# A change to a kernel

A Trainium2 kernel in raw Bass. Each change is traced through the code before it is run; then its result is given, and at the end why.

## The inputs

From the reference program:

~~~python
D_MODEL = 2048
BATCH = 1
SEQ = 256
DEPTH = 2
N_META = 16
GRID_W = 64
EPS = 1e-6
NA_HEADS = 8
NA_DIM = 128
NA_WIDTH = NA_HEADS * NA_DIM
WIN_H = 8
WIN_W = 16
NA_QB = 16
NA_KSPAN = NA_QB + WIN_W
ML_HEADS = 4
ML_QK = 128
ML_V = 256
ML_QK_WIDTH = ML_HEADS * ML_QK
ML_WIDTH = ML_HEADS * ML_V
ML_CHUNK = 64
MIX_WIDTH = NA_WIDTH + ML_WIDTH
EVEN_SIZES = (NA_WIDTH, NA_WIDTH, NA_WIDTH, ML_QK_WIDTH, ML_QK_WIDTH, ML_WIDTH, ML_WIDTH, 4 * ML_HEADS)
EVEN_IN = 3 * NA_WIDTH + 2 * ML_QK_WIDTH + 2 * ML_WIDTH + 4 * ML_HEADS
GLA_HEADS = 4
GLA_DK = 256
GLA_DV = 512
GLA_KW = GLA_HEADS * GLA_DK
GLA_VW = GLA_HEADS * GLA_DV
GLA_RANK = 16
GLA_TAU = 16.0
GLA_CHUNK = 64
ODD_SIZES = (GLA_KW, GLA_KW, GLA_VW, GLA_VW, GLA_RANK, GLA_RANK)
ODD_IN = 2 * GLA_KW + 2 * GLA_VW + 2 * GLA_RANK
D_FF = 5632
CONV_W = 3
N_EVEN = (DEPTH + 1) // 2
N_ODD = DEPTH // 2
kernel_name = 'hybrid_natten_mlstm_gla_encoder'
_drawn_inputs = setup_inputs
def setup_inputs(seed: int = 0) -> dict:
    key = jax.random.key(seed)
    ks = jax.random.split(key, 24)
    nrm = lambda kk, shape, scale: jax.random.normal(kk, shape, jnp.float32) * scale
    gain = lambda kk, shape: 1.0 + nrm(kk, shape, 0.02)
    f_bias = jnp.linspace(3.0, 6.0, ML_HEADS, dtype=jnp.float32)
    zeros_h = jnp.zeros((ML_HEADS,), jnp.float32)
    gate_offset = jnp.concatenate([zeros_h, f_bias, zeros_h, f_bias])
    return {
        'x': nrm(ks[0], (BATCH, SEQ, D_MODEL), 1.0),
        'meta_tokens': nrm(ks[1], (N_META, D_MODEL), 1.0),
        'norm_mix': gain(ks[2], (DEPTH, D_MODEL)),
        'norm_ffn': gain(ks[3], (DEPTH, D_MODEL)),
        'ab_w_in': nrm(ks[4], (N_EVEN, D_MODEL, EVEN_IN), D_MODEL ** -0.5),
        'ab_gate_bias': nrm(ks[5], (N_EVEN, 4 * ML_HEADS), 0.01) + gate_offset,
        'ab_q_gain': gain(ks[6], (N_EVEN, NA_DIM)),
        'ab_k_gain': gain(ks[7], (N_EVEN, NA_DIM)),
        'ab_rel_bias': nrm(ks[8], (N_EVEN, NA_HEADS, 2 * WIN_H - 1, 2 * WIN_W - 1), 0.02),
        'ab_ml_gain': gain(ks[9], (N_EVEN, ML_WIDTH)),
        'ab_w_out': nrm(ks[10], (N_EVEN, MIX_WIDTH, D_MODEL), MIX_WIDTH ** -0.5),
        'c_w_in': nrm(ks[11], (N_ODD, D_MODEL, ODD_IN), D_MODEL ** -0.5),
        'c_gate_up': nrm(ks[12], (N_ODD, 2, GLA_RANK, GLA_KW), GLA_RANK ** -0.5),
        'c_gate_bias': nrm(ks[13], (N_ODD, 2, GLA_KW), 0.1),
        'c_head_gain': gain(ks[14], (N_ODD, GLA_VW)),
        'c_w_out': nrm(ks[15], (N_ODD, GLA_VW, D_MODEL), GLA_VW ** -0.5),
        'ffn_w_up': nrm(ks[16], (DEPTH, D_MODEL, 2 * D_FF), D_MODEL ** -0.5),
        'ffn_conv_w': nrm(ks[17], (DEPTH, CONV_W, 2 * D_FF), CONV_W ** -0.5),
        'ffn_conv_b': nrm(ks[18], (DEPTH, 2 * D_FF), 0.01),
        'ffn_w_down': nrm(ks[19], (DEPTH, D_FF, D_MODEL), D_FF ** -0.5),
    }
def setup_inputs(seed=0):
    import zlib
    import numpy as np
    out = dict(_drawn_inputs(seed))
    spreads = {}
    factors = {'ab_q_gain': 8.0,
     'ab_k_gain': 8.0,
     'ab_rel_bias': 49.058,
     'ab_ml_gain': 5.2,
     'c_gate_bias': 2.868,
     'c_head_gain': 19.691,
     'ffn_conv_b': 5.145,
     'norm_ffn': 4.345}
    for name, (base, spread) in spreads.items():
        noise = np.random.default_rng([zlib.crc32(name.encode()), seed]).standard_normal(out[name].shape)
        drawn = base * np.exp(spread * noise) if base else spread * noise
        out[name] = __import__('jax').numpy.asarray(drawn.astype(out[name].dtype))
    for name, factor in factors.items():
        out[name] = (out[name] * factor).astype(out[name].dtype)
    return out
~~~

## The kernel

This version passes the check below. Parts that the changes do not touch are left out, as marked.

~~~python
import numpy as np
import concourse.bass as bass
from concourse import mybir
from contextlib import ExitStack
F32 = mybir.dt.float32
F32R = mybir.dt.float32r
BF16 = mybir.dt.bfloat16
U16 = mybir.dt.uint16
ALU = mybir.AluOpType
ACT = mybir.ActivationFunctionType
AX = mybir.AxisListType
P = 128
D = 2048
KT = D // P
SEQ, META = 256, 16
# ... lines 16 to 19 left out
GRID_W, WIN_W, WIN_H, ROWS = 64, 16, 8, SEQ // 64
# ... lines 21 to 55 left out
def build(nc, x, meta_tokens, norm_mix, norm_ffn, ab_w_in, ab_gate_bias, ab_q_gain, ab_k_gain,
# ... lines 57 to 93 left out
    for g, before in zip(gemms[1:], gemms):
# ... lines 95 to 99 left out
    with ctx:
# ... lines 101 to 109 left out
        act_hi = sb("act_hi", [P, KT, 2, T // 2], F32R)
        act_lo = sb("act_lo", [P, KT, 2, T // 2], F32R)
        raw = sb("raw", [P, 4, 4 * 256])
        w_hi = sb("w_hi", [P, 4, 4 * 256], F32R)
        w_lo = sb("w_lo", [P, 4, 4 * 256], F32R)
        ident = sb("ident", [P, P])
# ... lines 116 to 128 left out
        TB = T * 4
# ... lines 130 to 133 left out
        M = zone + 48 * TB + 3 * D * 4
# ... lines 135 to 189 left out
        kc = sb("kc", [P, 2, 2, T], at=M + 14 * TB)
# ... lines 191 to 199 left out
        tok_m = sb("tok_m", [P, 2, P], at=zone + 16 * TB)
        meta_g = sb("meta_g", [P, KT, META], at=zone + 24 * TB)
# ... lines 202 to 204 left out
        stage = sb("stage", [P, 9, P], at=M)
        ostage = sb("ostage", [P, 2, D], at=zone + 48 * TB)
        ostage_b = sb("ostage_b", [P, 256], at=zone + 48 * TB + 2 * D * 4)
        ps = ctx.enter_context(nc.psum_tensor("ps", [P, 8, 512], F32))
        pm = [ps[:, 4 + b, :] for b in range(4)]
        names = {}
        def S(name):
            if name not in names:
# ... lines 213 to 220 stand in the diff
            last_used last_added out_last sel_copied row_high row_split gup_high gup_split tail_rhigh tail_rsplit v_low ml_ptlow na_ptlow gl_ah gl_al
            nm_scores nm_max nm_exp nm_norm nm_ptdone nm_ptcopied
            pads ml_forget ml_input ml_c ml_cbk ml_ln ml_nm ml_en ml_cols ml_colc ml_cb ml_scores ml_x_done ml_w_done ml_pn ml_used
            ml_ptdone ml_ptcopied ml_pv ml_stored ml_normed ml_made po_sq po_sum po_ss po_rt po_gate
            gu_mm gu_x gu_neg gu_ln gu_min b_done gl_kc gl_km gl_up gl_g gl_cp gl_pv gl_stored
            lmask_done qv_mask_done out_done out_evac out_sent sel_done""".split()
        for n in all_sems:
            S(n)
        def bcast(ap, n, at=1):
            dims = [list(v) for v in ap.ap]
            dims.insert(at, [0, n])
            return bass.AP(ap.tensor, ap.offset, dims)
        def parted(ap):
            dims = [list(v) for v in ap.ap]
            step, n = dims.pop()
            return bass.AP(ap.tensor, ap.offset, dims + [[step, 2], [2 * step, n // 2]])
        def strided(ap, dims):
            return bass.AP(ap.tensor, ap.offset, [list(ap.ap[0])] + dims)
# ... lines 239 to 254 left out
        def total_of(ap, l, right):
# ... lines 256 to 262 left out
            return bass.AP(v.tensor, v.offset, dims)
# ... lines 264 to 268 left out
        def merged(hd, i):
            return kc[:, merges.index((hd, i)) % 2, :, :] if (hd, i) in merges else left_of(hd, "k")
        def woven(hd, j, t0, n, H):
# ... lines 272 to 274 left out
            return bass.AP(proj_all, x0, dims if H == 1 else dims + [[1, H]])
# ... lines 276 to 290 left out
        def before(t, table):
            return sum((len(v) if isinstance(v, tuple) else 1) for q, v in table.items() if q < t)
        NORM_V = [V_MIX, V_FFN, V_MIX + KT, V_FFN + KT]
        NORM_READY = [0, 32, 48, 80]
        NORM_EARLY = [0, 8, 12, 8]
# ... lines 296 to 304 stand in the diff
        ROW_LO = 32
        EVEN_VT = {17: ((0, 0), (1, 1)), 18: ((2, 0), (3, 1)), 28: ((4, 1),), 29: ((5, 1),), 30: ((6, 1),), 31: ((7, 1),),
                   78: ((8, 0), (9, 1)), 87: ((10, 3),), 88: ((11, 3),), 89: ((12, 3),), 95: ((13, 3),), 97: ((14, 3),), 99: ((15, 3),)}
        CB0 = 10
        MIX0, UNIT, PER_HEAD = 15, 3, 9
# ... lines 310 to 327 left out
        def closing(g, i, grp):
            return g["name"] == "down12" and isinstance(i, int) and i == g["iters"] - 1 and grp == 1
# ... lines 330 to 336 left out
        def _(sp):
            def fetch(g, i, s, wait=True):
                n = g["w"].shape[1]
                grp, c = s // g["gs"], s % g["gs"]
                kc = g["ks"][c]
                if wait:
                    sp.wait_ge(S("split_done"), (i + g["it0"]) * 8 + (s - 3))
                row = (g["row0"] + sum(g["ks"][:c])) * P
                if g["evac"] == "conv":
                    off, step = g["col0"] + grp * D_FF, 256
                else:
                    off, step = g["col0"] + grp * 256, g["ng"] * 256
                src = bass.AP(g["w"].tensor, g["w"].offset + row * n + off + i * step,
# ... lines 350 to 367 stand in the diff
            for v, n in ((norm_ffn, 32), (ab_ml_gain, 8), (c_head_gain, 16), (ab_q_gain, 1), (ab_k_gain, 1), (c_gate_bias, 16)):
                sp.dma_start(stage[at:at + n, 8, :], bass.AP(v.tensor, v.offset, [[P, n], [1, P]])).then_inc(S("param_in"), 16)
                at += n
            for s in range(4, 8):
                fetch(gemms[0], 0, s)
                if s >= 6:
                    for m in range(4 * (s - 6), 4 * (s - 5)):
                        layer, tap = m // 4, m % 4
                        v = ffn_conv_w[layer, tap] if tap < 3 else ffn_conv_b[layer]
                        sp.dma_start(stage[0:2 * FT, m, :], v.rearrange("(m p) -> m p", p=P)).then_inc(S("conv_in"), 16)
            for g in gemms:
                with sp.Fori(1 if g["it0"] == 0 else 0, g["iters"]) as i:
                    for s in range(8):
                        fetch(g, i, s)
            for n, (b, c0, cn) in enumerate(OUT_PARTS[:9]):
                sp.wait_ge(S("out_evac"), n + 1)
                sp.dma_start(out[0, b * P:(b + 1) * P, c0:c0 + cn], ostage[:, b, c0:c0 + cn]).then_inc(S("out_sent"), 16)
            sp.wait_ge(S("out_sent"), 16 * 10)
        @block.gpsimd
        def _(pool):
            chain = Chain(pool, S("pool_chain"))
            g_ = nc.gpsimd
            chain.link(g_.memset(ident[:, :], 0.0))
            g_.affine_select(out=ident[:, :], in_=ident[:, :], compare_op=ALU.not_equal, fill=1.0, base=0,
                             pattern=[[-1, P]], channel_multiplier=1).then_inc(S("const_done"), 1)
            pool.wait_ge(S("act_ready"), KT)
# ... lines 394 to 401 left out
            pool.wait_ge(S("par_evac"), 2)
# ... lines 403 to 411 left out
            def v_low(n, v):
                pool.wait_ge(S("vt_copied"), n + 1)
                c = VT_COL[n]
                g_.tensor_tensor(v_r[32:32 + META, c:c + P], v[:, n % 2, :], v_r[0:META, c:c + P].bitcast(F32),
                                 ALU.subtract).then_inc(S("v_low"), 1)
                pool.wait_ge(S("v_low"), n + 1)
            for t in range(QK_FIRST):
# ... lines 419 to 421 left out
                if hd is not None:
                    pool.wait_ge(S("ml_ptcopied"), 3 * hd + 3)
                    g_.tensor_tensor(ml_ptr[64:64 + META, :], ml_raw[:, :], ml_ptr[0:META, :].bitcast(F32),
                                     ALU.subtract).then_inc(S("ml_ptlow"), 1)
# ... lines 426 to 453 left out
            for t in range(META0, EVEN_TICKS):
# ... lines 455 to 458 left out
                if t in WEIGH_AT:
# ... lines 460 to 463 left out
                    g_.tensor_tensor(pt_r[64:64 + META, hd % 2, :], pt_raw[:, hd % 2, :], pt_r[0:META, hd % 2, :].bitcast(F32),
                                     ALU.subtract).then_inc(S("na_ptlow"), 1)
# ... lines 466 to 486 left out
            g_.tensor_scalar(qv_mask[:, 2:4], ident[0:META, META - 2:META], 2.0, None, ALU.mult)
            g_.tensor_copy(qv_mask[:, 4:5], ident[0:META, META - 1:META])
            g_.tensor_copy(qv_mask[:, 5:6], ident[0:META, META - 2:META - 1]).then_inc(S("qv_mask_done"), 1)
            for t in range(GL_TICKS):
                for n in GL_VT.get(t - 1, ()):
                    v_low(16 + n, vm)
                if t in AT_SPLIT:
                    hd = AT_SPLIT[t]
                    pool.wait_ge(S("gl_ah"), hd + 1)
                    g_.tensor_tensor(at_r[64:64 + META, Q0:T], at_m[0:META, hd % 2, Q0:T], at_r[0:META, Q0:T].bitcast(F32),
                                     ALU.subtract).then_inc(S("gl_al"), 1)
# ... lines 498 to 502 left out
                a, b = bc[:, 0, 2 * hd:2 * hd + 2, Q0:T], bc[:, 1, 2 * hd:2 * hd + 2, Q0:T]
                chain.link(g_.tensor_tensor(a, a, b, ALU.add))
                g_.tensor_tensor(a[:, 0, :], a[:, 0, :], a[:, 1, :], ALU.add).then_inc(S("po_sum"), 1)
        @block.scalar
# ... lines 507 to 513 stand in the diff
                              [[w.shape[1], P], [w.shape[1] * P, KT], [1, n]])).then_inc(S(arrived), 16)
            def load_more(q):
                if q == 0:
                    act.dma_start(gate_b[:, :], ab_gate_bias.rearrange("a g -> g a")).then_inc(S("tail_in"), 16)
                    load_tail(ab_w_in[0], AB_COLS, GATES, 0, "tail_in")
                elif q == 4:
                    load_tail(c_w_in[0], C_COLS, LRS, GATES, "c_tail_in")
            def hi(g, it, s):
                n = it + g["it0"]
                kc = g["ks"][s % g["gs"]]
                act.wait_ge(landed[s % 4], n * 32 + 16 * (s // 4 + 1))
                act.wait_ge(S("used"), n * 8 + (s - 3))
                A(w_hi[:, s % 4, 0:kc * 256], raw[:, s % 4, 0:kc * 256], ACT.Copy).then_inc(S("hi_done"), 1)
            def evac(g, i, grp, part=None):
# ... lines 528 to 531 left out
                if part != 2:
                    if grp == 0 and not (isinstance(c, int) and c == 0):
                        act.wait_ge(S("mid_done"), c * 2)
                    act.wait_ge(S("u_ready"), c * 2 + (grp + 1))
                    for m in range(2):
                        mt = i * 2 + (grp * FT + g["f0"] + m)
                        ins = A(acc[:, grp, m, o0:T], un[:, grp, m, o0:T], ACT.Identity,
                                bias=conv[:, g["layer"], 3, bass.ds(mt, 1)], scale=conv[:, g["layer"], 1, bass.ds(mt, 1)])
                    ins.then_inc(S("conv_mid"), 1)
                if grp == 1 and part != 1:
                    act.wait_ge(S("gates_done"), c + 1)
                    A(sg[:, :, o0:T], acc[:, 0, :, o0:T], ACT.Silu).then_inc(S("silu_done"), 1)
# ... lines 544 to 575 left out
            def norm_high(n, k):
                v0 = NORM_V[n]
                if n:
                    act.wait_ge(S("bank_free"), 2 + G[NORM_BEFORE[n]]["gr0"] + k // 2 + 1)
                A(act_hi[:, k, :, :], parted(h[:, k, :]), ACT.Copy, scale=vec[:, v0 + k:v0 + k + 1]).then_inc(S("x_hi"), 1)
            def square(q):
                A(sq[:, 4 * q:4 * q + 4, :], h[:, 4 * q:4 * q + 4, :], ACT.Square).then_inc(S("sq_ready"), 1)
            def square_tokens(b):
# ... lines 584 to 586 left out
                A(squared[:, b, :], tok[:, b, :], ACT.Square, accum_out=ssq[:, b:b + 1]).then_inc(S("ssq_ready"), 1)
# ... lines 588 to 596 left out
            def norm(n):
                g = G[NORM_BEFORE[n]]
                act.wait_ge(S("used"), 8 * (g["it0"] + g["iters"]))
                for k in range(NORM_EARLY[n], KT):
                    norm_high(n, k)
            def norm_side(n):
                for q in range(2 if n in SOON else 0, 4):
                    if n == 2 and q == 2:
                        act.wait_ge(S("gup_in"), 1)
                        for j in range(2):
                            act.dma_start(gup[RANK * j:RANK * (j + 1), j, :], c_gate_up[0, j]).then_inc(S("gup_in"), 16)
# ... lines 608 to 618 left out
                if n in (0, 2):
                    o, w = (0, GATES) if n == 0 else (GATES, LRS)
                    if n == 0:
                        act.wait_ge(S("tail_in"), 32)
                    else:
                        act.wait_ge(S("c_tail_in"), 16)
# ... lines 625 to 627 left out
                if n == 2:
                    act.wait_ge(S("gup_in"), 33)
# ... lines 630 to 649 left out
                if n == 0:
                    yield
                    act.wait_ge(S("par_done"), 2)
# ... lines 653 to 655 left out
                    A(vec[:, V_FFN:V_N], pm[3][:, 264 + V_FFN:264 + V_N], ACT.Copy).then_inc(S("par_evac"), 1)
# ... lines 657 to 668 left out
            def load_bias(n):
# ... lines 670 to 672 left out
                for rr in range(2):
                    r = 2 * qt + 1 - rr
                    dst = bias[64 * rr:64 * rr + 64, n % 4, META:T].rearrange("p (r c) -> p r c", r=ROWS)
                    off = ab_rel_bias.offset + hd * 15 * 31 + (WIN_H - 1 - r) * 31 + (WIN_W - 1) - (GRID_W - 1)
                    act.dma_start(dst, bass.AP(ab_rel_bias.tensor, off, [[1, GRID_W], [31, ROWS], [1, GRID_W]])).then_inc(S(f"bias_in{n % 4}"), 16)
            def even():
                M_ = ML_HEADS
                for t in range(EVEN_TICKS):
                    for n, b in EVEN_VT.get(t - 1, ()):
                        vt_copy(n, b)
                    if t == 1:
                        act.wait_ge(S("tail_evac"), 1)
                        act.wait_ge(S("pads"), 2)
                        for j in (1, 3, 0, 2):
                            dst = row_f[:, j // 2, :] if j % 2 else row_c[0:M_, j // 2, :]
                            act.dma_start(dst, tail[4 * j:4 * j + 4, :]).then_inc(S("ml_forget" if j % 2 else "ml_input"), 16)
# ... lines 689 to 729 left out
                    if hd is not None:
                        act.wait_ge(S("ml_pv"), hd + 1)
                        A(y_ml[:, 2 * hd:2 * hd + 2, :], ps[:, 4:6, 0:T], ACT.Copy).then_inc(S("ml_stored"), 1)
# ... lines 733 to 742 left out
                    if t in SIGMOID:
                        hd = SIGMOID[t]
                        act.wait_ge(S("bank_free"), 2 + G["na_in"]["gr0"])
# ... lines 746 to 758 left out
                    if t in QK_AT:
# ... lines 760 to 764 left out
                        act.wait_ge(S("bank_free"), 2 + G["na_in"]["gr0"] + 4 + k // 2 + 1)
# ... lines 766 to 788 left out
                    if t - 4 in NA_AT:
# ... lines 790 to 797 left out
                        for dst in (pt_r[0:META, hd % 2, :], pt_r[32:32 + META, hd % 2, :], pt_raw[:, hd % 2, :]):
                            if qt == 0:
                                A(dst[:, 0:META], na_mt[:, hd, :], ACT.Copy)
                            A(dst[:, t0:t0 + P], pm[2][0:META, 2 * P:3 * P][:, ::-1], ACT.Copy)
                        A(pt[:, hd % 2, :, t0:t0 + P], strided(pm[2][:, P - 1:P], [[P, 2], [-1, P]]),
                          ACT.Copy).then_inc(S("na_ptcopied"), 1)
                    if t - 1 in WEIGH_AT:
                        hd = WEIGH_AT[t - 1]
                        act.wait_ge(S("na_pv"), hd + 1)
                        if hd >= 4:
                            act.wait_ge(S("act_ready"), 24 + hd - 3)
                        A(ntmp[:, hd % 4, :], pm[3][:, 0:T], ACT.Copy).then_inc(S("na_stored"), 1)
                    if t in NA_HIGH:
                        hd = NA_HIGH[t]
                        if hd < 4:
                            act.wait_ge(S("used"), 8 * (G["ml_out"]["it0"] - 1) + 7)
                        act.wait_ge(S("na_stored"), hd + 1)
                        A(act_hi[:, 8 + hd, :, :], parted(ntmp[:, hd % 4, :]), ACT.Copy).then_inc(S("x_hi"), 1)
# ... lines 816 to 824 left out
                    for k in Y_SPLIT.get(t, ()):
                        act.wait_ge(S("used"), 8 * (G["ml_out"]["it0"] - 1) + 5 + k // 4)
                        act.wait_ge(S("ml_made"), k + 1)
                        A(act_hi[:, k, :, :], parted(y_ml[:, k, :]), ACT.Copy).then_inc(S("x_hi"), 1)
                    yield
            act.wait_ge(S("ones_done"), 1)
            act.wait_ge(S("const_done"), 2)
            A(rstd[:, 0:1], ones[:, 0:1], ACT.Copy)
            act.wait_ge(S("par_done"), 1)
            A(vec[:, 0:V_FFN], ps[:, 2, 0:V_FFN], ACT.Copy).then_inc(S("par_evac"), 1)
            act.wait_ge(S("par_evac"), 1)
            def first_high(p):
                act.wait_ge(S("xT_done"), 2 * p + 2)
# ... lines 838 to 849 stand in the diff
            def fill_odd(p):
# ... lines 851 to 865 stand in the diff
            hi(gemms[0], 0, 4)
            fill_odd(7)
            act.wait_ge(S("meta_in"), 16)
            A(squared_m[:, :], tok_m[:, :, :].rearrange("p j d -> p (j d)"), ACT.Square, accum_out=ssq[:, 2:3]).then_inc(S("ssq_ready"), 1)
            mixers = even()
# ... lines 871 to 904 left out
            def gla():
                act.wait_ge(S("bank_free"), 2 + G["v_in"]["gr0"])
                for t in range(GL_TICKS):
# ... lines 908 to 922 left out
                    if t in SILU:
                        hd = SILU[t]
                        act.wait_ge(S("bank_free"), 2 + G["v_in"]["gr0"] + 8 + 2 * (hd + 1))
# ... lines 926 to 956 left out
            def high(k):
                act.wait_ge(S("n_ready"), k + 1)
                act.wait_ge(S("used"), 8 * (G["gl_out0"]["it0"] - 1) + 5 + k // 4)
                A(act_hi[:, k, :, Q0 // 2:], parted(o_tile(k)[:, Q0:T]), ACT.Copy).then_inc(S("x_hi"), 1)
# ... lines 961 to 992 left out
        def _(dve):
# ... lines 994 to 996 left out
            V.memset(ones[:, :], 1.0).then_inc(S("ones_done"), 1)
# ... lines 998 to 1000 left out
            V.memset(eps[:, 1:2], EPS / GLA_SCALE ** 2).then_inc(S("const_done"), 1)
            dve.sem_inc(S("bank_free"), 2)
            V.memset(tail_st[:, :, GATES:LRS].bitcast(F32), 0.0)
            def lo(g, it, s):
                kc = g["ks"][s % g["gs"]]
                dve.wait_ge(S("hi_done"), (it + g["it0"]) * 8 + (s + 1))
                V.tensor_tensor(w_lo[:, s % 4, 0:kc * 256], raw[:, s % 4, 0:kc * 256],
                                w_hi[:, s % 4, 0:kc * 256].bitcast(F32), ALU.subtract).then_inc(S("split_done"), 1)
            def evac(g, i, grp, part=None):
# ... lines 1010 to 1013 left out
                if closing(g, i, grp):
                    for m in range(2):
                        if m:
                            dve.wait_ge(S("used"), n * 8 + 8)
                        else:
                            dve.wait_ge(S("last_used"), 1)
                        V.tensor_tensor(h[:, 14 + m, t0:T], ps[:, 2 * pair + m, 0:T - t0], h[:, 14 + m, t0:T], ALU.add).then_inc(S("last_added"), 1)
# ... lines 1021 to 1023 left out
                dve.wait_ge(S("used"), n * 8 + g["gs"] * (grp + 1))
                if g["evac"] == "resid":
# ... lines 1026 to 1029 left out
                    V.tensor_tensor(hh, banks, hh, ALU.add).then_inc(S("bank_free"), 1)
                    return
                rs = bcast(rstd[:, t0:T], 2)
                if g["evac"] == "v":
# ... lines 1034 to 1036 left out
                    V.tensor_tensor(ntmp[:, 2 * (gi % 2):2 * (gi % 2) + 2, :], banks, rs, ALU.mult).then_inc(S("bank_free"), 1)
                    return
                if g["evac"] == "store":
                    o = proj[:, bass.ds(i * 4 + (g["p0"] + 2 * grp), 2), t0:T]
                    V.tensor_tensor(o, banks, rs, ALU.mult).then_inc(S("bank_free"), 1)
# ... lines 1042 to 1045 left out
                if part != 2:
                    V.tensor_tensor(un[:, grp, :, t0:T], banks, rs, ALU.mult).then_inc(S("u_ready"), 1)
                    dve.wait_ge(S("u_ready"), c * 2 + (grp + 1))
                    dve.sem_inc(S("bank_free"), 1)
                if part == 1:
                    return
                dve.wait_ge(S("conv_mid"), c * 2 + (grp + 1))
# ... lines 1053 to 1063 left out
                if grp == 0:
                    ins.then_inc(S("gates_done"), 1)
                    dve.wait_ge(S("gates_done"), c + 1)
                    return
                link(ins)
                dve.wait_ge(S("silu_done"), c + 1)
                for m in range(2):
                    V.tensor_tensor(gp[:, m, o0:T], sg[:, m, o0:T], acc[:, 1, m, o0:T], ALU.mult).then_inc(S("mid_done"), 1)
# ... lines 1072 to 1152 left out
                V.tensor_scalar(r[:, 0:META], r[:, 0:META], ssq[:, 2:3], None, ALU.mult).then_inc(S("ssq_spread"), 1)
# ... lines 1154 to 1260 left out
            def even():
                one = bass.AP(ones, 0, [[P, ML_HEADS], [0, T]])
                for t in range(EVEN_TICKS):
                    if t == 4:
# ... lines 1265 to 1270 left out
                        V.tensor_tensor(row_c[0:ML_HEADS, :, :], row_c[0:ML_HEADS, :, :], row_b[:, :, :], ALU.subtract).then_inc(S("ml_c"), 1)
# ... lines 1272 to 1277 left out
                    if t == 7:
                        dve.wait_ge(S("row_high"), 1)
                        V.tensor_tensor(row_r[ROW_LO:ROW_LO + ML_HEADS, :, :], row_c[0:ML_HEADS, :, :],
                                        row_r[0:ML_HEADS, :, :].bitcast(F32), ALU.subtract).then_inc(S("row_split"), 1)
# ... lines 1282 to 1318 left out
                    for k in Y_SPLIT.get(t, ()):
                        dve.wait_ge(S("x_hi"), KT + k + 1)
                        V.tensor_tensor(act_lo[:, k, :, :], parted(y_ml[:, k, :]), act_hi[:, k, :, :].bitcast(F32),
                                        ALU.subtract).then_inc(S("act_ready"), 1)
# ... lines 1323 to 1325 left out
            def decays():
                for p in range(GLA_HEADS):
# ... lines 1328 to 1343 left out
                    V.scalar_tensor_tensor(b2, b2, 0.0, ge[:, :, :, :], ALU.min, ALU.subtract).then_inc(S("gu_min"), 1)
                    yield
                    yield
            def gates_side():
                dve.wait_ge(S("act_ready"), NORM_READY[2] + KT)
                V.memset(proj[:, 0:8, 0:Q0], 0.0)
                V.memset(gup[:, :, :], 0.0).then_inc(S("gup_in"), 1)
# ... lines 1351 to 1468 left out
            def low_gla(k):
                dve.wait_ge(S("x_hi"), 64 + k + 1)
                V.tensor_tensor(act_lo[:, k, :, Q0 // 2:], parted(o_tile(k)[:, Q0:T]), act_hi[:, k, :, Q0 // 2:].bitcast(F32),
                                ALU.subtract).then_inc(S("act_ready"), 1)
            def first_low(p):
                for k in (2 * p, 2 * p + 1):
# ... lines 1475 to 1509 stand in the diff
            lo(gemms[0], 0, 4)
            mixers = even()
            gemm(G["ml_in"], first=norm_side(0), beside=mixers)
            gemm(G["na_in"], beside=mixers)
# ... lines 1514 to 1539 left out
        def _(pe):
            mm = nc.tensor.matmul
            tr = nc.tensor.transpose
            def gemm(g, first=None, beside=None, last_beside=None):
                mid = g.get("mid")
                xh, xl = (g_hi, g_lo) if mid else (act_hi, act_lo)
# ... lines 1546 to 1548 left out
                def body(i, side=None):
                    n = i + g["it0"]
                    for s in range(8):
                        grp, c = s // g["gs"], s % g["gs"]
                        kc, k0 = g["ks"][c], sum(g["ks"][:c])
                        if c == 0:
                            pe.wait_ge(S("bank_free"), i * g["ng"] + (g["gr0"] + grp + 1))
                        opening = isinstance(n, int) and n == 0 and s < 4
                        if grp == 0 and not opening:
                            if mid:
# ... lines 1559 to 1578 stand in the diff
                            w0 = k * 256 + m * P
                            wh, wl = w_hi[:, s % 4, w0:w0 + P], w_lo[:, s % 4, w0:w0 + P]
                            end = c == g["gs"] - 1 and k == kc - 1
                            if g.get("wide") and not closing(g, i, grp):
                                mm(o2, wh, g_both[:, kk, :, :, t0 // 2:].rearrange("p c a b -> p c b a"), start=(c == 0 and k == 0), stop=False)
# ... lines 1584 to 1589 left out
                            if opening and j % 4 == 3:
                                for p in TURN_AFTER.get(2 * s + j // 4, ()):
                                    turn_in(p)
                        ins.then_inc(S("used"), 1)
# ... lines 1594 to 1604 left out
                else:
                    with pe.Fori(start, last) as i:
                        body(i)
                body(last, beside or last_beside)
            def turn_in(p):
# ... lines 1610 to 1615 stand in the diff
                for k in (2 * p, 2 * p + 1):
                    for b in range(2):
                        ins = tr(ps[:, PAIR_BANK[p] + k % 2, b * P:(b + 1) * P], tok[:, b, k * P:(k + 1) * P], ident[:, :])
                    ins.then_inc(S("xT_done"), 1)
            def warm(n):
                for t in range(n):
                    mm(ps[:, 0, 0:P], ones[:, :], ones[:, :], start=True, stop=True)
# ... lines 1623 to 1629 stand in the diff
                    yield
                if n == 0:
                    pe.wait_ge(S("h_dve"), 4)
                    pe.wait_ge(S("h_act"), 4)
                    pe.wait_ge(S("ssq_spread"), 1)
# ... lines 1635 to 1638 left out
                if n in (0, 2):
                    w = GATES if n == 0 else LRS
                    pe.wait_ge(S("tail_split"), n // 2 + 1)
                    for k in range(KT):
                        xh, xl = (x_[:, k, :, :].rearrange("p a b -> p b a") for x_ in (act_hi, act_lo))
# ... lines 1644 to 1650 left out
                if n == 0:
                    pe.wait_ge(S("conv_in"), 16 * 8)
                    for j in range(8):
                        b = pm[2] if j < 5 else pm[3]
                        ins = tr(b[:, 88 * (j % 5):88 * (j % 5 + 1)], stage[0:88, j, :], ident[0:88, 0:88])
                    pe.wait_ge(S("param_in"), 16 * 6)
                    ins = tr(pm[3][:, 264:264 + V_N], stage[0:V_N, 8, :], ident[0:V_N, 0:V_N])
                    ins.then_inc(S("par_done"), 1)
                    yield
            def vt(n, src, b):
                tr(pm[b][0:META, 2 * P:3 * P], src[:, 0:META], ident[:, :])
                tr(pm[b][:, 0:P], src[:, META:META + P], ident[:, :])
                tr(pm[b][:, P:2 * P], src[:, META + P:T], ident[:, :]).then_inc(S("vt_done"), 1)
# ... lines 1664 to 1669 left out
            def even():
                gr = G["na_in"]["gr0"]
                for t in range(EVEN_TICKS):
                    if t == 0:
                        pe.wait_ge(S("par_evac"), 2)
# ... lines 1675 to 1695 left out
                    if u is not None:
                        hd, (t0, tn) = u // 3, TILES[u % 3]
                        if u == 0:
                            pe.wait_ge(S("bank_free"), 2 + 4)
# ... lines 1700 to 1716 left out
                    if u is not None:
# ... lines 1718 to 1724 left out
                        tr(b[:, P:P + tn], ml_sum[0:tn, META + P:T], ident[0:tn, 0:tn]).then_inc(S("ml_ptdone"), 1)
# ... lines 1726 to 1742 left out
                    for n, b in EVEN_VT.get(t, ()):
                        if n < 8:
                            pe.wait_ge(S("bank_free"), 2 + 4 + n // 2 + 1)
                        else:
                            pe.wait_ge(S("bank_free"), 2 + gr + 8 + (n - 8) // 2 + 1)
# ... lines 1748 to 1780 left out
                    if t - 3 in NA_AT:
# ... lines 1782 to 1788 left out
                        tr(b[:, P:2 * P], na_p[:, n % 2, META + P:T], ident[:, :]).then_inc(S("na_ptdone"), 1)
# ... lines 1790 to 1823 left out
            def gla():
                pe.wait_ge(S("bank_free"), 2 + G["v_in"]["gr0"])
                pe.wait_ge(S("gu_x"), GLA_HEADS)
                for t in range(GL_TICKS):
# ... lines 1828 to 1833 left out
                    for n in GL_VT.get(t, ()):
                        pe.wait_ge(S("bank_free"), 2 + G["v_in"]["gr0"] + n // 2 + 1)
# ... lines 1836 to 1872 left out
                    gram(b[:, P:2 * P], META, P, META + P, P, lk, rq)
                    ins = gram(b[:, 2 * P:3 * P + META], META + P, P, 0, META + P, rk, lq)
                ins.then_inc(S("gl_g"), 1)
            pe.wait_ge(S("ones_done"), 1)
            warm(6)
# ... lines 1878 to 1886 stand in the diff
            gemm(G["na_in"], beside=mixers)
            gemm(G["ml_out"], beside=mixers)
            finish(mixers)
            gemm(G["na_out"])
# ... lines 1891 to 1909 left out
            def ending():
                for t in range(8 * 4):
                    if t == 29:
                        pe.wait_ge(S("bank_free"), 2 + G["down12"]["gr0"] + 7)
                        for b in range(2):
                            for j in range(2):
                                ins = tr(pm[2 + b][:, j * P:(j + 1) * P], h[:, 12 + j, TILES[1 + b][0]:TILES[1 + b][0] + P], ident[:, :])
                            ins.then_inc(S("out_done"), 1)
                    for b in range(2):
                        q = at_tick(t, 8 + 1 + 2 * b, 8, 3)
                        if q is not None:
                            n, t0 = 2 * q + b, TILES[1 + b][0]
                            pe.wait_ge(S("bank_free"), 2 + G["down12"]["gr0"] + 2 * (q + 1))
# ... lines 1923 to 1956 left out
~~~

## The check

Each version is built for the chip and then run in the instruction-level simulator with its race detector on. The run must end, and the outputs must be finite and agree with the reference within bounds. A version can fail by a data race, a semaphore race, a deadlock, NaN or inf, wrong values, a read of memory that it has not written, or a refusal by the build. The simulator fills memory that was never written with NaN and refuses most reads of bytes that still belong to an earlier tile. The race detector takes semaphore waits and drains, with what follows from them, as order. Queue order serves between TensorE's matmuls and transposes, except in the row-tile case below; on another engine it does not order a compute instruction's write after an earlier compute instruction's read, whatever the distance. It also counts as data races, when nothing orders them, two engines on one PSUM bank and 32-partition quadrant, reads included; two matmuls from different row tiles of one tiling mode into one bank and quadrant; and two Pool instructions in which different Q7 cores both read or both write the same 16 partitions, the cores being counted from each operand's start partition. A wait on an engine's compute instruction covers its earlier compute instructions. Most reads of SBUF or PSUM bytes last written under another tensor's name are refused, padding included.

## Change 1, to the kernel above

~~~diff
--- before.py
+++ after.py
@@ -213,8 +213,8 @@
                 names[name] = ctx.enter_context(nc.semaphore(name))
             return names[name]
         landed = [S(f"weights_landed{j}") for j in range(4)]
-        all_sems = """const_done ones_done half_in hi_half split_half meta_done meta_hi meta_ready ssq_ready ssq_spread gain_in param_in conv_in tail_in c_tail_in meta_in gup_in hi_done split_done used bank_free u_ready conv_mid gates_done
-            silu_done mid_done mid_split act_chain dve_chain pool_chain xT_done h_dve h_act par_done par_evac
+        all_sems = """const_done ones_done half_in0 half_in1 hi_half split_half meta_done meta_hi meta_ready ssq_ready ssq_spread gain_in param_in conv_in tail_in c_tail_in meta_in gup_in hi_done split_done used bank_free u_ready conv_mid gates_done
+            silu_done mid_done mid_split act_chain dve_chain pool_chain xT_done h_meta h_dve h_act par_done par_evac
             sq_ready sq_added ss_ready rt_ready rs_ready x_hi act_ready n_ready tail_high tail_split tail_done tail_evac
             vt_done vt_copied qk_sq qk_ss qk_rt qk_ready rq_rt bias_ready
             na_scores na_biased na_max na_exp na_norm na_ptdone na_ptcopied na_pv na_stored mask_done tail_added
@@ -296,9 +296,9 @@
         SOON = (1, 3)
         LATE, SOON_LATE = {6: 0, 7: 1}, {5: 0, 7: 1}
         PAIR_BANK = [4 if p % 3 == 0 else 6 if p % 3 == 1 else 2 for p in range(KT // 2)]
-        FETCH_AFTER = {2: 1, 4: 2, 6: 3}
+        FETCH_AFTER = {4: 2, 6: 3}
         TURN_AFTER = {0: (2,), 1: (3, 4), 2: (5,), 3: (6,), 4: (7,)}
-        meta_ps = ps[:, 1, 0:2 * P].rearrange("p (j t k) -> p k j t", j=2, t=META)
+        meta_ps = ps[:, 3, 2 * P:4 * P].rearrange("p (j t k) -> p k j t", j=2, t=META)
         NORM_BEFORE = [None, "na_out", "down02", "gl_out1"]
         VT_COL = [1024 + P * n for n in range(8)] + [P * n for n in range(8)] + [P * n for n in range(16)]
         EVEN_TICKS = 104
@@ -350,18 +350,19 @@
                               [[n, P], [n * P, kc], [1, 256]])
                 dst = raw[:, s % 4, 0:kc * 256].rearrange("p (k c) -> p k c", k=kc)
                 sp.dma_start(dst, src).then_inc(landed[s % 4], 16)
-            def fetch_half(b):
+            def fetch_half(s, b):
                 g = gemms[0]
                 n = g["w"].shape[1]
-                src = bass.AP(g["w"].tensor, g["w"].offset + 2 * b * P * n + g["col0"], [[n, P], [n * P, 2], [1, 256]])
-                dst = raw[:, 0, 512 * b:512 * (b + 1)].rearrange("p (k c) -> p k c", k=2)
-                sp.dma_start(dst, src).then_inc(landed[0] if b else S("half_in"), 16)
+                src = bass.AP(g["w"].tensor, g["w"].offset + (4 * s + 2 * b) * P * n + g["col0"], [[n, P], [n * P, 2], [1, 256]])
+                dst = raw[:, s, 512 * b:512 * (b + 1)].rearrange("p (k c) -> p k c", k=2)
+                sp.dma_start(dst, src).then_inc(landed[s] if b else S(f"half_in{s}"), 16)
+            sp.dma_start(stage[0:32, 8, :], bass.AP(norm_mix.tensor, norm_mix.offset, [[P, 32], [1, P]])).then_inc(S("gain_in"), 16)
             for p in range(KT // 2):
                 c0, n = 2 * p * P, 2 * P
                 sp.dma_start(tok[:, :, c0:c0 + n],
                              bass.AP(x.tensor, x.offset + c0, [[D, P], [P * D, 2], [1, n]])).then_inc(S(f"tok_in{p}"), 16)
-                if p < 2:
-                    fetch_half(p)
+                if p < 4:
+                    fetch_half(p // 2, p % 2)
                 if p in FETCH_AFTER:
                     fetch(gemms[0], 0, FETCH_AFTER[p], wait=False)
             at = 32
@@ -507,7 +508,6 @@
         def _(act):
             chain = Chain(act, S("act_chain"))
             A = nc.scalar.activation
-            act.dma_start(stage[0:32, 8, :], bass.AP(norm_mix.tensor, norm_mix.offset, [[P, 32], [1, P]])).then_inc(S("gain_in"), 16)
             act.dma_start(tok_m[:, :, :], bass.AP(meta_tokens.tensor, meta_tokens.offset, [[2 * P, P], [1, 2 * P]])).then_inc(S("meta_in"), 16)
             def load_tail(w, c0, n, o, arrived):
                 act.dma_start(tail_w[:, :, o:o + n], bass.AP(w.tensor, w.offset + c0,
@@ -838,12 +838,9 @@
                 for k in (2 * p, 2 * p + 1):
                     A(act_hi[:, k, :, META // 2:], parted(ps[:, PAIR_BANK[p] + k % 2, 0:SEQ]), ACT.Copy,
                       scale=vec[:, V_MIX + k:V_MIX + k + 1]).then_inc(S("x_hi"), 1)
-            def first_half(b):
-                if b:
-                    act.wait_ge(landed[0], 16)
-                else:
-                    act.wait_ge(S("half_in"), 16)
-                A(w_hi[:, 0, 512 * b:512 * (b + 1)], raw[:, 0, 512 * b:512 * (b + 1)], ACT.Copy).then_inc(S("hi_done" if b else "hi_half"), 1)
+            def first_half(s, b):
+                act.wait_ge(landed[s] if b else S(f"half_in{s}"), 16)
+                A(w_hi[:, s, 512 * b:512 * (b + 1)], raw[:, s, 512 * b:512 * (b + 1)], ACT.Copy).then_inc(S("hi_done" if b else "hi_half"), 1)
             def first_weights(q):
                 act.wait_ge(landed[q], 16)
                 A(w_hi[:, q, :], raw[:, q, :], ACT.Copy).then_inc(S("hi_done"), 1)
@@ -851,15 +848,17 @@
                 act.wait_ge(S("act_ready"), 2 * p + 2)
                 b = PAIR_BANK[p]
                 A(h[:, 2 * p:2 * p + 2, META:T], ps[:, b:b + 2, 0:SEQ], ACT.Copy).then_inc(S("h_act"), 1)
+            act.wait_ge(S("meta_done"), 2)
+            A(act_hi[:, :, :, 0:META // 2], parted(meta_g[:, :, :]), ACT.Copy).then_inc(S("meta_hi"), 1)
+            first_half(0, 0)
             for p in range(KT // 2):
                 first_high(p)
-                if p == 0:
-                    first_half(0)
-                    act.wait_ge(S("meta_done"), 2)
-                    A(act_hi[:, :, :, 0:META // 2], parted(meta_g[:, :, :]), ACT.Copy).then_inc(S("meta_hi"), 1)
                 if p == 1:
-                    first_half(1)
-                if p in (1, 3, 5):
+                    first_half(0, 1)
+                    first_half(1, 0)
+                if p == 2:
+                    first_half(1, 1)
+                if p in (3, 5):
                     first_weights((p + 1) // 2)
                 if p % 2 == 0 and p:
                     fill_odd(p - 1)
@@ -1475,35 +1474,35 @@
                     dve.wait_ge(S("x_hi"), k + 1)
                     V.scalar_tensor_tensor(act_lo[:, k, :, META // 2:], parted(ps[:, PAIR_BANK[p] + k % 2, 0:SEQ]), vec[:, V_MIX + k:V_MIX + k + 1],
                                            act_hi[:, k, :, META // 2:].bitcast(F32), ALU.mult, ALU.subtract).then_inc(S("act_ready"), 1)
-            def first_half(b):
-                dve.wait_ge(S("hi_done" if b else "hi_half"), 1)
+            def first_half(s, b):
+                dve.wait_ge(S("hi_done" if b else "hi_half"), s + 1)
                 c = 512 * b
-                V.tensor_tensor(w_lo[:, 0, c:c + 512], raw[:, 0, c:c + 512], w_hi[:, 0, c:c + 512].bitcast(F32),
+                V.tensor_tensor(w_lo[:, s, c:c + 512], raw[:, s, c:c + 512], w_hi[:, s, c:c + 512].bitcast(F32),
                                 ALU.subtract).then_inc(S("split_done" if b else "split_half"), 1)
             def fill_even(p):
                 b = PAIR_BANK[p]
                 V.tensor_copy(h[:, 2 * p:2 * p + 2, META:T], ps[:, b:b + 2, 0:SEQ]).then_inc(S("h_dve"), 1)
             dve.wait_ge(S("par_evac"), 1)
-            first_low(0)
             dve.wait_ge(S("meta_done"), 1)
             gains = vec[:, V_MIX:V_MIX + KT]
             V.tensor_tensor(meta_g[:, :, :].rearrange("p (k j) t -> p k j t", j=2), meta_ps,
                             bcast(gains.rearrange("p (k j) -> p k j", j=2), META, 3), ALU.mult).then_inc(S("meta_done"), 1)
-            V.tensor_copy(h[:, :, 0:META].rearrange("p (k j) t -> p k j t", j=2), meta_ps)
-            first_half(0)
+            dve.wait_ge(S("meta_done"), 2)
+            dve.wait_ge(S("meta_hi"), 1)
+            V.tensor_tensor(act_lo[:, :, :, 0:META // 2], parted(meta_g[:, :, :]), act_hi[:, :, :, 0:META // 2].bitcast(F32),
+                            ALU.subtract).then_inc(S("meta_ready"), 1)
+            first_half(0, 0)
             for p in range(KT // 2):
-                if p:
-                    first_low(p)
+                first_low(p)
                 if p == 0:
-                    dve.wait_ge(S("meta_done"), 2)
-                    dve.wait_ge(S("meta_hi"), 1)
-                    V.tensor_tensor(act_lo[:, :, :, 0:META // 2], parted(meta_g[:, :, :]), act_hi[:, :, :, 0:META // 2].bitcast(F32),
-                                    ALU.subtract).then_inc(S("meta_ready"), 1)
+                    V.tensor_copy(h[:, :, 0:META].rearrange("p (k j) t -> p k j t", j=2), meta_ps).then_inc(S("h_meta"), 1)
                 if p == 1:
-                    first_half(1)
-                if p == 1:
+                    first_half(0, 1)
                     fill_even(0)
-                if p in (1, 3, 5):
+                    first_half(1, 0)
+                if p == 2:
+                    first_half(1, 1)
+                if p in (3, 5):
                     lo(gemms[0], 0, (p + 1) // 2)
                 if p % 2 == 0 and p:
                     fill_even(p)
@@ -1559,20 +1558,20 @@
                                 pe.wait_ge(S("mid_split"), g["c0"] + (k0 + kc + 1) // 2)
                             else:
                                 pe.wait_ge(S("act_ready"), g["ready"] + k0 + kc)
-                        halved = isinstance(n, int) and n == 0 and s == 0
+                        halved = opening and s < 2
                         if halved:
                             pe.wait_ge(S("meta_ready"), 1)
-                            pe.wait_ge(S("split_half"), 1)
+                            pe.wait_ge(S("split_half"), s + 1)
                         else:
                             pe.wait_ge(S("split_done"), n * 8 + (s + 1))
                         pairs = [(m, k) for m in range(2) for k in range(kc)]
                         if opening:
-                            pairs = [(m, k) for k0_ in (0, 2) for m in range(2) for k in (k0_, k0_ + 1)]
+                            pairs = [(m, k) for k in range(kc) for m in range(2)]
                         for j, (m, k) in enumerate(pairs):
-                            if opening and j % 4 == 0:
-                                pe.wait_ge(S("act_ready"), k0 + k + 2)
+                            if opening and m == 0:
+                                pe.wait_ge(S("act_ready"), k0 + k + 1)
                             if halved and j == 4:
-                                pe.wait_ge(S("split_done"), 1)
+                                pe.wait_ge(S("split_done"), s + 1)
                             o = ps[:, 2 * (grp % 2) + m, 0:T - t0]
                             o2 = ps[:, 2 * (grp % 2) + m, :].rearrange("p (a b) -> p a b", a=2)
                             kk = g["x0"] + k0 + k
@@ -1610,6 +1609,7 @@
                 pe.wait_ge(S(f"tok_in{p}"), 16)
                 if p == 2:
                     pe.wait_ge(S("par_evac"), 1)
+                    pe.wait_ge(S("h_meta"), 1)
                 if p >= 3:
                     pe.wait_ge(S("act_ready"), 2 * (p - 3) + 2)
                     pe.wait_ge(S("h_act" if (p - 3) % 2 else "h_dve"), (p - 3) // 2 + 1)
@@ -1623,7 +1623,7 @@
             def turn_meta():
                 pe.wait_ge(S("meta_in"), 16)
                 for j in range(2):
-                    ins = tr(ps[:, 1, j * P:(j + 1) * P], tok_m[:, j, :], ident[:, :])
+                    ins = tr(ps[:, 3, (2 + j) * P:(3 + j) * P], tok_m[:, j, :], ident[:, :])
                 ins.then_inc(S("meta_done"), 1)
             def norm_side(n):
                 for t in range(4 if n in SOON else 5 if n else 6):
@@ -1878,9 +1878,9 @@
             pe.wait_ge(S("const_done"), 2)
             pe.wait_ge(S("gain_in"), 16)
             tr(ps[:, 2, 0:V_FFN], stage[0:V_FFN, 8, :], ident[0:V_FFN, 0:V_FFN]).then_inc(S("par_done"), 1)
+            turn_meta()
             turn_in(0)
             warm(2)
-            turn_meta()
             turn_in(1)
             mixers = even()
             gemm(G["ml_in"], first=norm_side(0), beside=mixers)
~~~

### Trace

1. Hunks in order.
 - Semaphore list: `half_in` becomes `half_in0`, `half_in1`; `h_meta` is added.
 - `FETCH_AFTER` loses `2: 1`; `meta_ps` moves from bank 1, columns 0..255, to bank 3, columns 256..511.
 - SP: `fetch_half(s, b)` covers slots 0 and 1 of `raw`; the `norm_mix` load into `stage[0:32, 8, :]` moves to the head of SP.
 - ACT: that load is dropped. `first_half(s, b)` is generalised; the meta split and `first_half(0, 0)` precede the loop; slot 1 is done in halves at p = 1 and 2.
 - DVE: the same reorder; the copy of `meta_ps` into `h` now follows `first_low(0)` and increments `h_meta`.
 - PE gemm: halves for s < 2, k-major pairs, a wait on `act_ready` per k. `turn_in(2)` waits `h_meta`. `turn_meta` targets bank 3 and is issued before `turn_in(0)`.

2. Names and count. The printed list holds 139 names. With 4 `weights_landed`, 8 `tok_in` and 4 `bias_in` that makes 155, and the Trainium skill's overview gives 256 semaphores per core, of which some are reserved. `S(f"half_in{s}")` is called with s in {0, 1}, and both names exist.

3. SP fetches. For p = 0..3, `fetch_half(p // 2, p % 2)` gives (0,0), (0,1), (1,0), (1,1). Row offsets are `(4 * s + 2 * b) * P * n`: k-tiles 0, 2, 4, 6. For s = 1, `fetch` would start at row `sum(g["ks"][:1])`, which is 4 tiles at four per slot, so the halves cover the same rows. The destination `raw[:, s, 512*b:512*(b+1)]` fills 1024 columns. The increments are `half_in0`, `landed[0]`, `half_in1`, `landed[1]`, 16 each. Slots 2 and 3 come after p = 4 and p = 6 with `wait=False`, into fresh slots. Could two DMAs share one count? `landed[1]` next rises from `fetch` s = 5, which waits `split_done` ≥ 2; that increment follows ACT's wait on `landed[1]` ≥ 16 through `hi_done`. No mixing.

4. Weight counters. ACT order: (0,0) gives `hi_half` 1; (0,1) `hi_done` 1; (1,0) `hi_half` 2; (1,1) `hi_done` 2. `first_weights((p+1)//2)` at p = 3, 5 handles q = 2, 3, for `hi_done` 3 and 4. DVE `first_half(s, b)` waits for s + 1 of the matching semaphore; `lo` for s = 2, 3 waits `hi_done` 3, 4. So `split_half` reaches 1, 2 and `split_done` 1, 2, 3, 4. SP overwrites `raw` slot 0 after `split_done` ≥ 1. Is the (0,0) read covered? That DVE read precedes (0,1) on DVE, and a wait on an engine's compute instruction covers its earlier compute instructions; ACT's reads precede it through `hi_done`. Slot 1 goes the same way at `split_done` 2.

5. PE's halves. For s < 2, `split_half` ≥ s+1 is waited first, and at j = 4 `split_done` ≥ s+1. With `pairs = [(m, k) for k in range(kc) for m in range(2)]`, j = 0..3 covers k = 0, 1 and j = 4 is (m 0, k 2). The column index is `k * 256 + m * P`, so k < 2 lies in columns 0..511, exactly half 0. The activation wait, at each m = 0, is `act_ready` ≥ k0+k+1; DVE increments once per k in order, after `x_hi` k+1. m = 1 at the same k follows in queue order. `start` at c = 0, k = 0 is still the first matmul in each of banks 0 and 1, and k = kc-1 is still last for each. The last pair carries `used`. The product lines at 1584 to 1589 are left out, but the diff leaves them alone.

6. Bank 3. `turn_meta` writes `ps[:, 3, (2 + j) * P:(3 + j) * P]`, columns 256 and 384 onward, matching `meta_ps`. DVE reads it twice: the gain multiply after `meta_done` ≥ 1, and the copy into `h`. Which PE work falls beside those reads? `turn_in(0)` writes banks 4, 5; `warm(2)` bank 0; `turn_in(1)` banks 6, 7; opening matmuls banks 0, 1. The first rival is `turn_in(2)`, with `PAIR_BANK[2]` = 2, writing banks 2 and 3. It waits `h_meta` ≥ 1, which follows both DVE reads, and `par_evac` ≥ 1 for ACT's read of bank 2. ACT's read of bank 2 beside PE's meta transposes in bank 3 concerns different banks, which the PSUM page of the Trainium skill permits.
 Group 1 (s ≥ 4) later writes banks 2, 3, last read for p = 5 by `fill_odd(5)`. Its s = 4 waits `split_done` 5, hence `hi_done` 5, issued on ACT after `fill_odd(5)`. DVE's reads of that pair precede its own `lo(..., 4)`.

7. Is the meta chain live? ACT waits `par_done`, increments `par_evac`, then waits `meta_done` 2. DVE waits `par_evac` 1 and `meta_done` 1 (PE, needing only `meta_in`), multiplies into `meta_g`, `meta_done` 2. ACT writes the `act_hi` meta columns, `meta_hi` 1. DVE waits `meta_done` 2 for its own write and `meta_hi`, then writes `act_lo`, `meta_ready`. PE is not needed after `turn_meta`, and `turn_meta` comes before any wait on ACT or DVE beyond constants. Neither engine waits for the other twice round. `gain_in` comes from SP's first DMA.

8. Loop deadlock, by hand.
 - s = 0, first half: `act_ready` 1, 2 from `first_low(0)`, fed by `turn_in(0)`. `turn_in(2)` then needs `h_meta`, the next DVE instruction: no wait on PE.
 - s = 0, second half: `first_low(1)` and (0,1), fed by `turn_in(1)`. `turn_in(3)` needs `h_dve` 1, `fill_even(0)` at DVE p = 1, ahead of (1,0). `turn_in(4)` needs `act_ready` 4 and `h_act` 1: `fill_odd(1)` at ACT p = 2, after `first_high(2)` (`xT_done` 6, already met by `turn_in(2)`) and (1,1), which needs only its DMA.
 - s = 1: `split_half` 2 and `act_ready` 5, 6 from pair 2; `turn_in(5)` needs `h_dve` 2, `fill_even(2)` after DVE (1,1). Then k = 6, 7 use pair 3, already turned. `turn_in(6)` needs `h_act` 2, from ACT p = 4, with pair 4 turned.
 - s = 2: pair 4 and `lo` 2; `turn_in(7)` needs `h_dve` 3, `fill_even(4)`. s = 3: pairs 6 and 7 already turned.
 Every turn precedes its need.

9. The moved `h` copy. It writes `h[:, :, 0:META]`, while `fill_even` and `fill_odd` write `META:T`: disjoint. It still precedes `fill_even(0)`, so any `h_dve` wait covers it. The `squared_m` read uses `tok_m`, which nothing here overwrites. `meta_hi` and `first_high` write disjoint `act_hi` columns (0..7 against 8 onward).

10. Bank sharing between ACT and DVE. DVE reads pair bank k after `x_hi` k+1, while ACT moves to the other bank or waits `act_ready` 2p+2 before `fill_odd`. `fill_even(0)` at DVE p = 1 reads banks 4, 5; ACT finished them before `x_hi` 2, and its next reads are banks 6, 7 and 2, 3. Pair 3, in bank 4, is turned only after `h_dve` 1. Clean.

11. Weighing. No count disagrees, no cycle appears, and the values are the same with k-major accumulation. The riskiest new access is the meta data in bank 3 against `turn_in(2)`; `pe.wait_ge(S("h_meta"), 1)` closes it. The forecast is that the version should pass, with left-out lines the remaining doubt.

Verdict before the run: it passes the check (chance of passing: 90 in 100).

### Result

The version passed the check. It also gave the right result on a Trainium2 chip.

## Why change 1 passed

A near version failed with a data race:

~~~text
PsumBankConflict: PSUM bank conflict (core 0): PE WRITE(ps) and the earlier DVE READ(ps) both use PSUM bank 1, partitions 0-31, and nothing orders them: the earlier instruction is DVE instruction #12 and engine PE is only synchronized with DVE instructions through #10.
Prior Instruction I-5831 : DVE TensorCopy out=[dt.float32@h_49_set:[[4352, 128], [272, 16], [1, 16]]] in=[dt.float32@ps_set+512:[[4096, 128], [1, 8], [8, 32]]]  update:S[h_meta]++1
[cut]
~~~

From that version to this one:

~~~diff
--- before.py
+++ after.py
@@ -299,5 +299,5 @@
         FETCH_AFTER = {4: 2, 6: 3}
         TURN_AFTER = {0: (2,), 1: (3, 4), 2: (5,), 3: (6,), 4: (7,)}
-        meta_ps = ps[:, 1, 0:2 * P].rearrange("p (j t k) -> p k j t", j=2, t=META)
+        meta_ps = ps[:, 3, 2 * P:4 * P].rearrange("p (j t k) -> p k j t", j=2, t=META)
         NORM_BEFORE = [None, "na_out", "down02", "gl_out1"]
         VT_COL = [1024 + P * n for n in range(8)] + [P * n for n in range(8)] + [P * n for n in range(16)]
@@ -1610,4 +1610,5 @@
                 if p == 2:
                     pe.wait_ge(S("par_evac"), 1)
+                    pe.wait_ge(S("h_meta"), 1)
                 if p >= 3:
                     pe.wait_ge(S("act_ready"), 2 * (p - 3) + 2)
@@ -1623,5 +1624,5 @@
                 pe.wait_ge(S("meta_in"), 16)
                 for j in range(2):
-                    ins = tr(ps[:, 1, j * P:(j + 1) * P], tok_m[:, j, :], ident[:, :])
+                    ins = tr(ps[:, 3, (2 + j) * P:(3 + j) * P], tok_m[:, j, :], ident[:, :])
                 ins.then_inc(S("meta_done"), 1)
             def norm_side(n):
~~~

The new risk comes from moving DVE's `V.tensor_copy(h[:, :, 0:META]...)` of `meta_ps` behind `first_half(0, 0)`, with `first_low(0)` now between the two. In the kernel before the change it preceded `first_half(0)`, so PE's wait on `split_half` covered it although `meta_ps` lay in bank 1.

PE's new k-major opening writes bank 1 at m = 1, k = 0, after `act_ready` ≥ 1. That semaphore is raised by the first half of `first_low(0)`, two DVE instructions before the copy. The near version kept bank 1. Its message names DVE #12, reading `ps_set+512` (bank 1) and raising `h_meta`, with PE synchronized only through #10. The PE instruction is not named; it is likely that matmul.

The passing version puts `turn_meta` and `meta_ps` in bank 3, columns 256 to 511. The opening matmuls write only banks 0 and 1. The first later PE write to bank 3 is `turn_in(2)`, held by `pe.wait_ge(S("h_meta"), 1)`. Bank 3 without that wait is not run.

The deciding rule, in the message and the PSUM page: PE's write and DVE's read must be ordered on a shared bank and quadrant, even at different addresses. The wait sequence for the opening turns also closes: each turn's `h_dve` or `h_act` comes before PE needs that pair.

The trace in hindsight. The forecast was right. Step 6 decided it: it listed PE's writes by bank, found `turn_in(2)` as the first rival in bank 3 and closed it with the `h_meta` wait. Step 8 rightly closed the deadlock question.

Step 2 is false: "The printed list holds 139 names" should be 135, and "that makes 155" should be 151. Both stay below the 256 on the core, of which some are reserved, and the version passed, so the conclusion stands.

Step 5 rested on left-out product lines and said so. The pass settles that doubt for this version.

To carry over. When a PSUM read is moved later past an instruction whose semaphore releases TensorE, list the next TensorE writes to that bank and check that the wait before the first one covers the moved read.
